# A change to a kernel

A Trainium2 kernel in Tile. Each change is traced through the code before it is run; then its result is given, and at the end why.

## The inputs

From the reference program:

~~~python
D_MODEL = 1024
BATCH = 1
SEQ = 256
DEPTH = 2
N_MIXERS = 2
HEAD_DIM = 64
N_HEADS = D_MODEL // HEAD_DIM
MIX_WIDTH = N_HEADS * HEAD_DIM
N_KV_A = max(1, N_HEADS // 8)
N_KV_B = max(1, N_HEADS // 4)
WINDOW = 128
MOBA_BLOCK = 256
MOBA_TOPK = 3
MOBA_Q_CHUNK = 16
ROPE_THETA = 10000.0
NORM_EPS = 1e-5
NEG = -1e30
N_LAYERS_A = (DEPTH + 1) // 2
N_LAYERS_B = DEPTH // 2
IN_A = 2 * MIX_WIDTH + 2 * N_KV_A * HEAD_DIM
IN_B = 2 * MIX_WIDTH + 2 * N_KV_B * HEAD_DIM
kernel_name = "hybrid_swa_sink_moba_gated"
_drawn_inputs = setup_inputs
def setup_inputs(seed: int = 0) -> dict:
    key = jax.random.key(seed)
    ks = jax.random.split(key, 7)
    x = jax.random.normal(ks[0], (BATCH, SEQ, D_MODEL), jnp.float32)
    norm_g = 1.0 + 0.02 * jax.random.normal(ks[1], (DEPTH, D_MODEL), jnp.float32)
    w_in_a = jax.random.normal(ks[2], (N_LAYERS_A, D_MODEL, IN_A), jnp.float32) * D_MODEL ** -0.5
    sinks_a = jax.random.normal(ks[3], (N_LAYERS_A, N_HEADS), jnp.float32)
    w_in_b = jax.random.normal(ks[4], (N_LAYERS_B, D_MODEL, IN_B), jnp.float32) * D_MODEL ** -0.5
    w_out = jax.random.normal(ks[5], (DEPTH, MIX_WIDTH, D_MODEL), jnp.float32) * MIX_WIDTH ** -0.5
    final_g = 1.0 + 0.02 * jax.random.normal(ks[6], (D_MODEL,), jnp.float32)
    return {"x": x, "norm_g": norm_g, "w_in_a": w_in_a, "sinks_a": sinks_a,
            "w_in_b": w_in_b, "w_out": w_out, "final_g": final_g}
def setup_inputs(seed=0):
    import zlib
    import numpy as np
    out = dict(_drawn_inputs(seed))
    spreads = {}
    factors = {'norm_g': 8.0, 'sinks_a': 3.151, 'final_g': 2.729}
    for name, (base, spread) in spreads.items():
        noise = np.random.default_rng([zlib.crc32(name.encode()), seed]).standard_normal(out[name].shape)
        drawn = base * np.exp(spread * noise) if base else spread * noise
        out[name] = __import__('jax').numpy.asarray(drawn.astype(out[name].dtype))
    for name, factor in factors.items():
        out[name] = (out[name] * factor).astype(out[name].dtype)
    return out
~~~

## The kernel

This version passes the check below.

~~~python
from contextlib import ExitStack
import numpy as np
import concourse.bass as bass
import concourse.tile as tile
from concourse import mybir
from concourse._compat import with_exitstack
F32 = mybir.dt.float32
F32R = mybir.dt.float32r
AF = mybir.ActivationFunctionType
OP = mybir.AluOpType
S, D, H, HD, P = 256, 1024, 16, 64, 128
KT = D // P
T = S // P
KS = 2
EPS = 1e-5
NEG = -1e30
@with_exitstack
def trunk(ctx: ExitStack, tc: tile.TileContext, xT, gv, sinks, consts, wkva, w, outT):
    nc = tc.nc
    const = ctx.enter_context(tc.tile_pool(name="const", bufs=1))
    wp = ctx.enter_context(tc.tile_pool(name="wp", bufs=4))
    act = ctx.enter_context(tc.tile_pool(name="act", bufs=1))
    work = ctx.enter_context(tc.tile_pool(name="work", bufs=2))
    psum = ctx.enter_context(tc.tile_pool(name="psum", bufs=2, space=bass.MemoryType.PSUM))
    h = const.tile([P, KT, S], F32)
    for i in range(2):
        nc.scalar.dma_start(h[:, 4 * i:4 * i + 4], xT[:, 4 * i:4 * i + 4])
    g = const.tile([P, 3, KT], F32)
    nc.scalar.dma_start(g, gv)
    cst = const.tile([P, 896], F32)
    nsink = const.tile([P, H], F32)
    ident = cst[:, 0:128]
    cs = cst[:, 128:384].rearrange("p (c t d) -> p c t d", c=2, t=T)
    mask = {0: cst[:, 640:896], 1: cst[:, 384:640]}
    m0 = cst[:, 768:896]
    chunks = []
    def load(src):
        n = src.shape[-1]
        t = []
        for i in range(KT // KS):
            r = wp.tile([P, KS, n], F32, name="wraw", bufs=4)
            nc.sync.dma_start(r, src[:, KS * i:KS * i + KS])
            t.append(r)
        chunks.append(t)
    def split(j):
        hi, lo = [], []
        for r in chunks[j]:
            n = r.shape[-1]
            a = wp.tile([P, KS, n], F32R, name="whi", bufs=6)
            b = wp.tile([P, KS, n], F32R, name="wlo", bufs=6)
            nc.scalar.activation(a, r, AF.Copy)
            nc.vector.tensor_sub(b, r, a.bitcast(F32))
            for k in range(KS):
                hi.append(a[:, k])
                lo.append(b[:, k])
        return hi, lo
    load(wkva)
    nc.scalar.dma_start(cst, consts)
    nc.scalar.dma_start(nsink, sinks)
    for j in range(w.shape[0]):
        load(w[j])
    ones = const.tile([P, 2], F32)
    nc.vector.memset(ones, 1.0)
    mhalf = const.tile([P, T], F32)
    nc.vector.memset(mhalf, -0.5)
    sink = const.tile([P, H], F32)
    nc.vector.tensor_copy(sink, nsink)
    nc.vector.tensor_scalar(nsink, sink, -1.0, None, op0=OP.mult)
    acc = {}
    def split_h(layer, k):
        hi = act.tile([P, S], F32R, name=f"hh{k}")
        lo = act.tile([P, S], F32R, name=f"hl{k}")
        gc = g[:, layer, k:k + 1]
        nc.scalar.activation(hi, h[:, k], AF.Copy, scale=gc)
        nc.vector.scalar_tensor_tensor(lo, h[:, k], gc, hi.bitcast(F32), op0=OP.mult, op1=OP.subtract)
        return hi, lo
    def square(layer, k):
        if k == 0:
            a = work.tile([P, S], F32, name="acc")
            nc.scalar.activation(a, h[:, k], AF.Square)
            acc[layer] = a
        else:
            q = work.tile([P, S], F32, name="sq")
            nc.scalar.activation(q, h[:, k], AF.Square)
            nc.gpsimd.tensor_add(acc[layer], acc[layer], q)
    def stats(layer):
        a = acc[layer]
        ps = psum.tile([P, T, 2], F32, name="mm", bufs=3)
        for t in range(T):
            nc.tensor.matmul(ps[:, t], a[:, t * P:(t + 1) * P], ones, start=True, stop=True)
        ms = work.tile([P, T], F32, name="ms")
        nc.vector.tensor_scalar(ms, ps[:, :, 0], 1.0 / D, EPS, op0=OP.mult, op1=OP.add)
        r = work.tile([P, T], F32, name="rstd")
        nc.gpsimd.tensor_tensor(r, ms, mhalf, op=OP.pow)
        pr = psum.tile([P, S], F32, name="mm", bufs=3)
        for t in range(T):
            nc.tensor.matmul(pr[:, t * P:(t + 1) * P], r[:, t:t + 1].to_broadcast([P, P]), ident,
                             start=True, stop=True)
        return r, pr
    hs = [(split_h(0, k), square(0, k))[0] for k in range(KT)]
    for layer in range(2):
        nkv = 2 if layer == 0 else 4
        per = H // nkv
        if layer == 0:
            jq, jz, jo = [1, 2], [3, 4], [5, 6]
            jkv = 0
        else:
            jkv, jq, jz, jo = 7, [8, 9], [10, 11], [12, 13]
        def proj(hw, t, n):
            hi, lo = hw
            ps = psum.tile([P, n], F32, name="mm", bufs=3)
            for k in range(KT):
                xh = hs[k][0][:, t * P:(t + 1) * P]
                xl = hs[k][1][:, t * P:(t + 1) * P]
                nc.tensor.matmul(ps, xh, hi[k], start=k == 0, stop=False)
                nc.tensor.matmul(ps, xh, lo[k], start=False, stop=False)
                nc.tensor.matmul(ps, xl, hi[k], start=False, stop=k == KT - 1)
            return ps
        hw = split(jkv)
        pkv = [proj(hw, t, 2 * nkv * HD) for t in range(T)]
        rstd, pr = stats(layer)
        rh = work.tile([P, S], F32, name="rh")
        nc.vector.tensor_scalar(rh, pr, 0.5, None, op0=OP.mult)
        csr = work.tile([P, 2, T, HD], F32, name="csr")
        for t in range(T):
            nc.vector.tensor_scalar(csr[:, :, t], cs[:, :, t], rstd[:, t:t + 1], None, op0=OP.mult)
        def rope(ps, t, n):
            pv = ps.rearrange("p (n d) -> p n d", d=HD)
            t1 = work.tile([P, n, HD], F32, name="t1")
            t2 = work.tile([P, n, HD], F32, name="t2")
            nc.vector.tensor_mul(t1, pv, csr[:, 0, t, None, :].to_broadcast([P, n, HD]))
            nc.vector.tensor_mul(t2, pv, csr[:, 1, t, None, :].to_broadcast([P, n, HD]))
            nc.vector.tensor_sub(t1[:, :, :32], t1[:, :, :32], t2[:, :, 32:])
            nc.vector.tensor_add(t1[:, :, 32:], t1[:, :, 32:], t2[:, :, :32])
            return t1
        vs = act.tile([P, T, nkv, HD], F32, name="vs")
        ks = act.tile([P, nkv, 2, S], F32R, name="ks")
        for t in range(T):
            ps = pkv[t]
            nc.scalar.activation(vs[:, t], ps[:, nkv * HD:].rearrange("p (n d) -> p n d", d=HD), AF.Copy,
                                 scale=rstd[:, t:t + 1])
            kr = rope(ps[:, :nkv * HD], t, nkv)
            kst = work.tile([P, nkv, 3, HD], F32R, name="kst")
            nc.scalar.activation(kst[:, :, 0], kr, AF.Copy)
            nc.vector.tensor_sub(kst[:, :, 1], kr, kst[:, :, 0].bitcast(F32))
            nc.gpsimd.tensor_copy(kst[:, :, 2], kst[:, :, 0].bitcast(F32))
            for n0 in range(0, nkv, 2):
                pt = psum.tile([P, 4, P], F32, name="tr")
                for n in range(2):
                    for f in range(2):
                        nc.tensor.transpose(pt[:, 2 * n + f],
                                            kst[:, n0 + n, f:f + 2].rearrange("p a d -> p (a d)").bitcast(F32), ident)
                nc.scalar.activation(ks[:, n0:n0 + 2, :, t * P:(t + 1) * P],
                                     pt.rearrange("p (n f) s -> p n f s", n=2), AF.Copy)
        gt = [(act.tile([P, S], F32R, name=f"gh{k}"), act.tile([P, S], F32R, name=f"gl{k}")) for k in range(KT)]
        sz = act.tile([P, KT, S], F32, name="sz")
        def q_part(c):
            hw = split(jq[c])
            qs = act.tile([P, 8, S], F32R, name="qs", bufs=2)
            for t in range(T):
                ps = proj(hw, t, 512)
                q = rope(ps, t, 8)
                qst = work.tile([P, 8, 2, HD], F32R, name="qst")
                nc.scalar.activation(qst[:, :, 0], q, AF.Copy)
                nc.gpsimd.tensor_sub(qst[:, :, 1], q, qst[:, :, 0].bitcast(F32))
                for n0 in range(0, 8, 4):
                    pt = psum.tile([P, 4, P], F32, name="tr")
                    for n in range(4):
                        nc.tensor.transpose(pt[:, n],
                                            qst[:, n0 + n].rearrange("p a d -> p (a d)").bitcast(F32), ident)
                    nc.scalar.activation(qs[:, n0:n0 + 4, t * P:(t + 1) * P], pt, AF.Copy)
            return qs
        def attn(c, b, qs):
            nk = (b + 1) * P
            mx = work.tile([P, 8], F32, name="mx")
            nm = work.tile([P, 8], F32, name="nm")
            rs = work.tile([P, 8], F32, name="rs")
            pT = [work.tile([P, 8, P], F32, name=f"pT{kt}") for kt in range(b + 1)]
            es = work.tile([P, 8], F32, name="es")
            for q4 in range(2):
                sm = work.tile([P, 4, nk], F32, name="sm")
                hsl = slice(4 * q4, 4 * q4 + 4)
                for n0 in range(0, 4, 2):
                    sc = psum.tile([P, 2, S], F32, name="sc")
                    for n in range(2):
                        hd = 4 * q4 + n0 + n
                        kv = (8 * c + hd) // per
                        for f in range(2):
                            nc.tensor.matmul(sc[:, n], qs[:, hd, b * P:(b + 1) * P], ks[:, kv, f],
                                             start=f == 0, stop=f == 1)
                    for n in range(2):
                        hd = 4 * q4 + n0 + n
                        nc.vector.tensor_tensor_reduce(
                            out=sm[:, n0 + n], in0=sc[:, n, :nk], in1=m0 if b == 0 else mask[layer], scale=1.0,
                            scalar=-3e38, op0=OP.add, op1=OP.max, accum_out=mx[:, hd:hd + 1])
                if layer == 0:
                    ns = nsink[:, 8 * c + 4 * q4:8 * c + 4 * q4 + 4]
                    nc.vector.scalar_tensor_tensor(nm[:, hsl], mx[:, hsl], -0.125, ns, op0=OP.mult, op1=OP.min)
                    nc.vector.tensor_add(es[:, hsl], nm[:, hsl], sink[:, 8 * c + 4 * q4:8 * c + 4 * q4 + 4])
                    nc.scalar.activation(es[:, hsl], es[:, hsl], AF.Exp)
                else:
                    nc.vector.tensor_scalar(nm[:, hsl], mx[:, hsl], -0.125, None, op0=OP.mult)
                for n in range(4):
                    hd = 4 * q4 + n
                    nc.scalar.activation(sm[:, n], sm[:, n], AF.Exp, bias=nm[:, hd:hd + 1], scale=0.125,
                                         accum_out=rs[:, hd:hd + 1])
                if layer == 0:
                    nc.vector.tensor_add(rs[:, hsl], rs[:, hsl], es[:, hsl])
                ri = work.tile([P, 4], F32, name="ri")
                nc.vector.reciprocal(ri, rs[:, hsl])
                nc.gpsimd.tensor_mul(sm, sm, ri[:, :, None].to_broadcast([P, 4, nk]))
                for kt in range(b + 1):
                    pt = psum.tile([P, 4, P], F32, name="tr")
                    for n in range(4):
                        nc.tensor.transpose(pt[:, n], sm[:, n, kt * P:(kt + 1) * P], ident)
                    if kt == 0:
                        nc.scalar.activation(pT[kt][:, hsl], pt, AF.Copy)
                    else:
                        nc.vector.tensor_copy(pT[kt][:, hsl], pt)
            po = psum.tile([P, 4, P], F32, name="o", bufs=1)
            nv = 8 // per if per < 8 else 1
            for v in range(nv):
                kv = (8 * c) // per + v
                np_ = 4 // nv
                for par in range(2):
                    for kt in range(b + 1):
                        nc.tensor.matmul(po[64 * par:64 * par + 64, v * np_:(v + 1) * np_], vs[:, kt, kv],
                                         pT[kt][:, v * per + par:(v + 1) * per:2], start=kt == 0, stop=kt == b)
            return po
        def zproj(c):
            hi, lo = split(jz[c])
            for f in range(4):
                ps = psum.tile([P, S], F32, name="mm", bufs=3)
                for k in range(KT):
                    wh = hi[k][:, f * P:(f + 1) * P]
                    wl = lo[k][:, f * P:(f + 1) * P]
                    nc.tensor.matmul(ps, wh, hs[k][0], start=k == 0, stop=False)
                    nc.tensor.matmul(ps, wh, hs[k][1], start=False, stop=False)
                    nc.tensor.matmul(ps, wl, hs[k][0], start=False, stop=k == KT - 1)
                z = work.tile([P, S], F32, name="z")
                th = work.tile([P, S], F32, name="th")
                nc.vector.tensor_mul(z, ps, rh)
                nc.scalar.activation(th, z, AF.Tanh)
                nc.vector.scalar_tensor_tensor(sz[:, 4 * c + f], th, 1.0, z, op0=OP.add, op1=OP.mult)
        def gate(c, b, po):
            gf = work.tile([P, 4, P], F32, name="gf")
            sl = slice(b * P, (b + 1) * P)
            nc.vector.tensor_mul(gf, po, sz[:, 4 * c:4 * c + 4, sl])
            for f in range(4):
                gh, gl = gt[4 * c + f]
                nc.scalar.activation(gh[:, sl], gf[:, f], AF.Copy)
                nc.vector.tensor_sub(gl[:, sl], gf[:, f], gh[:, sl].bitcast(F32))
        qs0 = q_part(0)
        qs1 = q_part(1)
        po = attn(0, 0, qs0)
        zproj(0)
        gate(0, 0, po)
        po = attn(0, 1, qs0)
        gate(0, 1, po)
        zproj(1)
        for b in range(T):
            po = attn(1, b, qs1)
            gate(1, b, po)
        nhs = []
        for c in range(2):
            hi, lo = split(jo[c])
            for f in range(4):
                dt = 4 * c + f
                ps = psum.tile([P, S], F32, name="mm", bufs=3)
                for k in range(KT):
                    wh = hi[k][:, f * P:(f + 1) * P]
                    wl = lo[k][:, f * P:(f + 1) * P]
                    nc.tensor.matmul(ps, wh, gt[k][0], start=k == 0, stop=False)
                    nc.tensor.matmul(ps, wh, gt[k][1], start=False, stop=False)
                    nc.tensor.matmul(ps, wl, gt[k][0], start=False, stop=k == KT - 1)
                nc.vector.tensor_add(h[:, dt], h[:, dt], ps)
                if layer == 0:
                    nhs.append(split_h(1, dt))
                square(layer + 1, dt)
        hs = nhs
    rstd, pr = stats(2)
    rb = work.tile([P, S], F32, name="rh")
    nc.vector.tensor_copy(rb, pr)
    for k in range(KT):
        o = act.tile([P, S], F32, name="of", tag=f"hh{k}")
        nc.vector.scalar_tensor_tensor(o, h[:, k], g[:, 2, k:k + 1], rb, op0=OP.mult, op1=OP.mult)
        nc.sync.dma_start(outT[:, k], o)
def _constants():
    pos = np.arange(S, dtype=np.float32)
    inv = (10000.0 ** (-np.arange(0, HD, 2) / HD)).astype(np.float32)
    ang = pos[:, None] * inv[None, :]
    c, s = np.cos(ang), np.sin(ang)
    tab = np.stack([np.concatenate([c, c], 1), np.concatenate([s, s], 1)])
    tab = tab.reshape(2, T, P, HD).transpose(2, 0, 1, 3).reshape(P, 2 * T * HD)
    i = np.arange(P)[:, None]
    j = np.arange(P)[None, :]
    low = np.where(j <= i, 0.0, NEG)
    upp = np.where(j > i, 0.0, NEG)
    return np.concatenate([np.eye(P), tab, np.zeros((P, P)), low, upp, low], 1).astype(np.float32)
def kernel(x, norm_g, w_in_a, sinks_a, w_in_b, w_out, final_g):
    import concourse.bacc as bacc
    from concourse.bass_utils import run_bass_kernel_spmd
    def pack(a):
        return a.reshape(KT, P, -1, 512).transpose(2, 1, 0, 3)
    def feat(a):
        return a.reshape(-1, KT, P).transpose(2, 0, 1)
    x, norm_g, w_in_a, sinks_a, w_in_b, w_out, final_g = map(
        np.asarray, (x, norm_g, w_in_a, sinks_a, w_in_b, w_out, final_g))
    wa, wb = w_in_a[0], w_in_b[0]
    arrays = {
        "xT": x[0].T.reshape(KT, P, S).transpose(1, 0, 2),
        "gv": np.concatenate([feat(norm_g), feat(final_g)], 1),
        "sinks": np.broadcast_to(sinks_a, (P, H)),
        "consts": _constants(),
        "wkva": wa[:, 1024:1280].reshape(KT, P, 256).transpose(1, 0, 2),
        "w": np.concatenate([pack(wa[:, :1024]), pack(wa[:, 1280:]), pack(w_out[0]), pack(wb[:, 1024:1536]),
                             pack(wb[:, :1024]), pack(wb[:, 1536:]), pack(w_out[1])]),
    }
    arrays = {k: np.ascontiguousarray(v) for k, v in arrays.items()}
    nc = bacc.Bacc("TRN2", target_bir_lowering=False, num_devices=1)
    args = [nc.dram_tensor(k, v.shape, mybir.dt.from_np(v.dtype), kind="ExternalInput").ap()
            for k, v in arrays.items()]
    args.append(nc.dram_tensor("outT", (P, KT, S), F32, kind="ExternalOutput").ap())
    with tile.TileContext(nc) as tc:
        trunk(tc, *args)
    r = run_bass_kernel_spmd(nc, [arrays], core_ids=[0])
    o = r.results[0]["outT"]
    return np.ascontiguousarray(o.transpose(1, 0, 2).reshape(D, S).T)[None]
~~~

## The check

Each version is built for the chip and then run in the instruction-level simulator with its race detector on. The run must end, and the outputs must be finite and agree with the reference within bounds. A version can fail by a data race, a semaphore race, a deadlock, NaN or inf, wrong values, a read of memory that it has not written, or a refusal by the build. The simulator fills memory that was never written with NaN and refuses most reads of bytes that still belong to an earlier tile. Tile gives a tile its slot at its first write; tiles of one tag take their slots in the order in which the code first writes them, while other ready work may be reordered; a deadlock over slots is found when the kernel is built.

## Change 1, to the kernel above

~~~diff
--- before.py
+++ after.py
@@ -1,4 +1,4 @@
-from contextlib import ExitStack
+from contextlib import ExitStack, contextmanager
 import numpy as np
 import concourse.bass as bass
 import concourse.tile as tile
@@ -12,6 +12,8 @@
 KT = D // P
 T = S // P
 KS = 2
+PRI = dict(skv=-8, kv=1, sq0=2, q0=5, sz0=8, z0=30, a00=20, a01=22, sq1=10, q1=40, a10=42, a11=44, sz1=41, z1=50,
+           so0=48, o0=60, so1=61, o1=70)
 EPS = 1e-5
 NEG = -1e30
 @with_exitstack
@@ -22,11 +24,17 @@
     act = ctx.enter_context(tc.tile_pool(name="act", bufs=1))
     work = ctx.enter_context(tc.tile_pool(name="work", bufs=2))
     psum = ctx.enter_context(tc.tile_pool(name="psum", bufs=2, space=bass.MemoryType.PSUM))
+    @contextmanager
+    def at(p):
+        old = tc.cur_priority
+        tc.cur_priority = int(p * 1000)
+        yield
+        tc.cur_priority = old
     h = const.tile([P, KT, S], F32)
-    for i in range(2):
-        nc.scalar.dma_start(h[:, 4 * i:4 * i + 4], xT[:, 4 * i:4 * i + 4])
     g = const.tile([P, 3, KT], F32)
     nc.scalar.dma_start(g, gv)
+    for i in range(4):
+        nc.scalar.dma_start(h[:, 2 * i:2 * i + 2], xT[:, 2 * i:2 * i + 2])
     cst = const.tile([P, 896], F32)
     nsink = const.tile([P, H], F32)
     ident = cst[:, 0:128]
@@ -75,19 +83,18 @@
         nc.vector.scalar_tensor_tensor(lo, h[:, k], gc, hi.bitcast(F32), op0=OP.mult, op1=OP.subtract)
         return hi, lo
     def square(layer, k):
-        if k == 0:
-            a = work.tile([P, S], F32, name="acc")
-            nc.scalar.activation(a, h[:, k], AF.Square)
-            acc[layer] = a
+        q = work.tile([P, S], F32, name="sq", bufs=4)
+        nc.scalar.activation(q, h[:, k], AF.Square)
+        if k < 6 and k % 3:
+            nc.gpsimd.tensor_add(acc[layer][-1], acc[layer][-1], q)
         else:
-            q = work.tile([P, S], F32, name="sq")
-            nc.scalar.activation(q, h[:, k], AF.Square)
-            nc.gpsimd.tensor_add(acc[layer], acc[layer], q)
+            acc.setdefault(layer, []).append(q)
     def stats(layer):
         a = acc[layer]
         ps = psum.tile([P, T, 2], F32, name="mm", bufs=3)
         for t in range(T):
-            nc.tensor.matmul(ps[:, t], a[:, t * P:(t + 1) * P], ones, start=True, stop=True)
+            for i in range(len(a)):
+                nc.tensor.matmul(ps[:, t], a[i][:, t * P:(t + 1) * P], ones, start=i == 0, stop=i == len(a) - 1)
         ms = work.tile([P, T], F32, name="ms")
         nc.vector.tensor_scalar(ms, ps[:, :, 0], 1.0 / D, EPS, op0=OP.mult, op1=OP.add)
         r = work.tile([P, T], F32, name="rstd")
@@ -97,15 +104,17 @@
             nc.tensor.matmul(pr[:, t * P:(t + 1) * P], r[:, t:t + 1].to_broadcast([P, P]), ident,
                              start=True, stop=True)
         return r, pr
-    hs = [(split_h(0, k), square(0, k))[0] for k in range(KT)]
+    hs = [split_h(0, k) for k in range(KT)]
+    for k in range(KT):
+        square(0, k)
     for layer in range(2):
         nkv = 2 if layer == 0 else 4
         per = H // nkv
         if layer == 0:
-            jq, jz, jo = [1, 2], [3, 4], [5, 6]
+            jq, jz, jo = [1, 3], [2, 4], [5, 6]
             jkv = 0
         else:
-            jkv, jq, jz, jo = 7, [8, 9], [10, 11], [12, 13]
+            jkv, jq, jz, jo = 7, [8, 10], [9, 11], [12, 13]
         def proj(hw, t, n):
             hi, lo = hw
             ps = psum.tile([P, n], F32, name="mm", bufs=3)
@@ -116,7 +125,9 @@
                 nc.tensor.matmul(ps, xh, lo[k], start=False, stop=False)
                 nc.tensor.matmul(ps, xl, hi[k], start=False, stop=k == KT - 1)
             return ps
-        hw = split(jkv)
+        with at(100 * layer + PRI["skv"]):
+            hw = split(jkv)
+        tc.cur_priority = int(1000 * (100 * layer + PRI["kv"]))
         pkv = [proj(hw, t, 2 * nkv * HD) for t in range(T)]
         rstd, pr = stats(layer)
         rh = work.tile([P, S], F32, name="rh")
@@ -155,7 +166,8 @@
         gt = [(act.tile([P, S], F32R, name=f"gh{k}"), act.tile([P, S], F32R, name=f"gl{k}")) for k in range(KT)]
         sz = act.tile([P, KT, S], F32, name="sz")
         def q_part(c):
-            hw = split(jq[c])
+            with at(B + PRI["sq%d" % c]):
+                hw = split(jq[c])
             qs = act.tile([P, 8, S], F32R, name="qs", bufs=2)
             for t in range(T):
                 ps = proj(hw, t, 512)
@@ -228,20 +240,22 @@
                                          pT[kt][:, v * per + par:(v + 1) * per:2], start=kt == 0, stop=kt == b)
             return po
         def zproj(c):
-            hi, lo = split(jz[c])
-            for f in range(4):
-                ps = psum.tile([P, S], F32, name="mm", bufs=3)
-                for k in range(KT):
-                    wh = hi[k][:, f * P:(f + 1) * P]
-                    wl = lo[k][:, f * P:(f + 1) * P]
-                    nc.tensor.matmul(ps, wh, hs[k][0], start=k == 0, stop=False)
-                    nc.tensor.matmul(ps, wh, hs[k][1], start=False, stop=False)
-                    nc.tensor.matmul(ps, wl, hs[k][0], start=False, stop=k == KT - 1)
-                z = work.tile([P, S], F32, name="z")
-                th = work.tile([P, S], F32, name="th")
-                nc.vector.tensor_mul(z, ps, rh)
-                nc.scalar.activation(th, z, AF.Tanh)
-                nc.vector.scalar_tensor_tensor(sz[:, 4 * c + f], th, 1.0, z, op0=OP.add, op1=OP.mult)
+            with at(B + PRI["sz%d" % c]):
+                hi, lo = split(jz[c])
+            with at(B + PRI["z%d" % c]):
+                for f in range(4):
+                    ps = psum.tile([P, S], F32, name="mm", bufs=3)
+                    for k in range(KT):
+                        wh = hi[k][:, f * P:(f + 1) * P]
+                        wl = lo[k][:, f * P:(f + 1) * P]
+                        nc.tensor.matmul(ps, wh, hs[k][0], start=k == 0, stop=False)
+                        nc.tensor.matmul(ps, wh, hs[k][1], start=False, stop=False)
+                        nc.tensor.matmul(ps, wl, hs[k][0], start=False, stop=k == KT - 1)
+                    z = work.tile([P, S], F32, name="z")
+                    th = work.tile([P, S], F32, name="th")
+                    nc.vector.tensor_mul(z, ps, rh)
+                    nc.scalar.activation(th, z, AF.Tanh)
+                    nc.vector.scalar_tensor_tensor(sz[:, 4 * c + f], th, 1.0, z, op0=OP.add, op1=OP.mult)
         def gate(c, b, po):
             gf = work.tile([P, 4, P], F32, name="gf")
             sl = slice(b * P, (b + 1) * P)
@@ -250,34 +264,43 @@
                 gh, gl = gt[4 * c + f]
                 nc.scalar.activation(gh[:, sl], gf[:, f], AF.Copy)
                 nc.vector.tensor_sub(gl[:, sl], gf[:, f], gh[:, sl].bitcast(F32))
-        qs0 = q_part(0)
-        qs1 = q_part(1)
-        po = attn(0, 0, qs0)
+        B = 100 * layer
+        def outp(c, last):
+            with at(B + PRI["so%d" % c]):
+                hi, lo = split(jo[c])
+            with at(B + PRI["o%d" % c]):
+                for dt in range(KT):
+                    ps = psum.tile([P, S], F32, name="mm", bufs=3)
+                    c0 = (dt % 4) * P
+                    for k in range(4):
+                        wh = hi[2 * k + dt // 4][:, c0:c0 + P]
+                        wl = lo[2 * k + dt // 4][:, c0:c0 + P]
+                        gh, gl = gt[4 * c + k]
+                        nc.tensor.matmul(ps, wh, gh, start=k == 0, stop=False)
+                        nc.tensor.matmul(ps, wh, gl, start=False, stop=False)
+                        nc.tensor.matmul(ps, wl, gh, start=False, stop=k == 3)
+                    nc.vector.tensor_add(h[:, dt], h[:, dt], ps)
+                    if last:
+                        if layer == 0:
+                            nhs.append(split_h(1, dt))
+                        square(layer + 1, dt)
+        def attn_c(c, qs):
+            for b in range(T):
+                with at(B + PRI["a%d%d" % (c, b)]):
+                    gate(c, b, attn(c, b, qs))
+        nhs = []
+        with at(B + PRI["q0"]):
+            qs0 = q_part(0)
         zproj(0)
-        gate(0, 0, po)
-        po = attn(0, 1, qs0)
-        gate(0, 1, po)
+        attn_c(0, qs0)
+        with at(B + PRI["q1"]):
+            qs1 = q_part(1)
         zproj(1)
-        for b in range(T):
-            po = attn(1, b, qs1)
-            gate(1, b, po)
-        nhs = []
-        for c in range(2):
-            hi, lo = split(jo[c])
-            for f in range(4):
-                dt = 4 * c + f
-                ps = psum.tile([P, S], F32, name="mm", bufs=3)
-                for k in range(KT):
-                    wh = hi[k][:, f * P:(f + 1) * P]
-                    wl = lo[k][:, f * P:(f + 1) * P]
-                    nc.tensor.matmul(ps, wh, gt[k][0], start=k == 0, stop=False)
-                    nc.tensor.matmul(ps, wh, gt[k][1], start=False, stop=False)
-                    nc.tensor.matmul(ps, wl, gt[k][0], start=False, stop=k == KT - 1)
-                nc.vector.tensor_add(h[:, dt], h[:, dt], ps)
-                if layer == 0:
-                    nhs.append(split_h(1, dt))
-                square(layer + 1, dt)
+        attn_c(1, qs1)
+        outp(0, False)
+        outp(1, True)
         hs = nhs
+    tc.cur_priority = 300000
     rstd, pr = stats(2)
     rb = work.tile([P, S], F32, name="rh")
     nc.vector.tensor_copy(rb, pr)
@@ -302,6 +325,10 @@
     from concourse.bass_utils import run_bass_kernel_spmd
     def pack(a):
         return a.reshape(KT, P, -1, 512).transpose(2, 1, 0, 3)
+    def pack_out(a):
+        return a.reshape(2, 4, P, 1024).transpose(0, 2, 1, 3).reshape(2, P, KT, 512)
+    def heads(q, z):
+        return np.stack([pack(q), pack(z)], 1).reshape(4, P, KT, 512)
     def feat(a):
         return a.reshape(-1, KT, P).transpose(2, 0, 1)
     x, norm_g, w_in_a, sinks_a, w_in_b, w_out, final_g = map(
@@ -313,8 +340,8 @@
         "sinks": np.broadcast_to(sinks_a, (P, H)),
         "consts": _constants(),
         "wkva": wa[:, 1024:1280].reshape(KT, P, 256).transpose(1, 0, 2),
-        "w": np.concatenate([pack(wa[:, :1024]), pack(wa[:, 1280:]), pack(w_out[0]), pack(wb[:, 1024:1536]),
-                             pack(wb[:, :1024]), pack(wb[:, 1536:]), pack(w_out[1])]),
+        "w": np.concatenate([heads(wa[:, :1024], wa[:, 1280:]), pack_out(w_out[0]), pack(wb[:, 1024:1536]),
+                             heads(wb[:, :1024], wb[:, 1536:]), pack_out(w_out[1])]),
     }
     arrays = {k: np.ascontiguousarray(v) for k, v in arrays.items()}
     nc = bacc.Bacc("TRN2", target_bir_lowering=False, num_devices=1)
~~~

### Trace

1. Hunks in order.
- Imports, `PRI` and `at(p)`: set `tc.cur_priority`; scheduling only.
- Loads: `g` first, `h` in four DMAs of two k-tiles.
- `square`: every k allocates `q` under tag `sq`, `bufs=4`; some are kept in the list `acc[layer]`, others are added into `acc[layer][-1]` on GpSimd. Tag `acc` goes away.
- `stats`: one accumulation group over `len(a)` tiles per t, in one `mm` PSUM tile.
- `hs`: all `split_h(0,k)`, then all `square(0,k)`.
- `jq`, `jz` become [1,3],[2,4] and [8,10],[9,11].
- Priorities around `split(jkv)`, `q_part`, `zproj`; new name `B`.
- New `outp(c,last)` and `attn_c`; order is q0, z0, attention 0, q1, z1, attention 1, `outp(0)`, `outp(1)`.
- Host: `pack_out`, `heads`, new `w` concatenation.

2. Loads. `h[:, 2*i:2*i+2]` for i=0..3 covers k 0-1, 2-3, 4-5, 6-7, so all eight k-tiles are written from the same slices of `xT`. `g` is still written before `split_h` reads it.

3. Slots of `sq`, run by hand for layer 0 with `if k < 6 and k % 3`.
- k=0: 0%3=0, kept. Slot A.
- k=1: 1%3=1, added into q0. Slot B, released after the add.
- k=2: added into q0. Slot C, released.
- k=3: kept. Three live at most so far; q3 holds one slot.
- k=4, k=5: added into q3, each takes one of the two slots not held and releases it after the add.
- k=6: `k < 6` false, kept. k=7: kept.
The list is [q0, q3, q6, q7], four tiles. Does a transient tile ever need a fifth slot? Tiles of the tag are first written in code order. At q6's first write the held tiles are q0 and q3, plus q4 and q5 until their adds finish. Those adds read q3 and q4 or q5, all already written, so they finish without waiting on q6. q6 then takes the third slot, q7 the fourth. The peak is 4 of 4. The sum is q0+q1+q2, q3+q4+q5, q6, q7, which covers all eight squares.

4. Release of the four kept tiles. They are read by the `stats(layer)` matmuls into `ps` of tag `mm`, `bufs=3`. In layer 0, `pkv` holds two `mm` slots until `rope`, which needs `rstd`. `ps` takes the third; `pr` waits for `ps` to be released by `ms = ps[:, :, 0]...`, and that read needs nothing later. `pr` is freed by the `rh` copy, after which `rope` frees `pkv`. No cycle forms, and none of these steps needs an `sq` slot.

For layer 1, `square(1, dt)` runs inside `outp(1, True)`. The layer 0 tiles were released by `stats(0)`, long before. Each `square(1, dt)` reads `h[:, dt]` after `tensor_add(h[:, dt], h[:, dt], ps)`, and that `ps` is released by the add itself, not by the square. `stats(1)` frees the four tiles before `square(2, dt)` in layer 1's `outp(1)`, and `stats(2)` reads the last four.

5. PSUM flags in `stats`. `ps` is [P,2,2] in one bank. For t=0: i=0 with start, i=1..3 accumulate. For t=1: start again at columns 2-3. The Trainium skill, page "PSUM — Partial Sum Buffer", states that a first matmul clears the written-bits of the bank but not its data, and that matmuls complete in program order. The warning concerns two open groups. Could the scheduler place t=1's start between t=0's matmuls? All eight write one tile at the same priority setting, in code order t=0 then t=1. t=1's i=0 needs only q0, while t=0's i=3 needs q7, so the risk is a reorder of t=1's start ahead of t=0's tail. Tile tracks same-bank accesses within a tensor and gives two TensorE instructions queue order, so t=0's group closes at `stop=i == len(a) - 1` before t=1 opens. After that its data is only read. This is the tightest point of the change.

6. Host packing of q and z. `pack(q)` gives (2,P,KT,512); `np.stack([...],1)` gives (2,2,P,KT,512), reshaped to [q0,z0,q1,z1]. `w` index j is chunk j+1: chunks 1-4 are q0,z0,q1,z1, chunks 5-6 out, chunk 7 kv, chunks 8-11 q0,z0,q1,z1, chunks 12-13 out. `jq=[1,3]`, `jz=[2,4]`, `[8,10]`, `[9,11]` match. The z width is 2304−1280=1024 in layer A and 2560−1536=1024 in layer B.

7. Chunk order against `wraw`, `bufs=4`. Loads are written in chunk order and `split` is called 0,1,2,3,4,5,6, then 7..13. The orders agree, so each raw tile is consumed as it arrives. `whi` and `wlo` have six slots with four tiles per chunk. A chunk's tiles are released by its own matmuls, which need `mm` slots written in the same code order. `split(jo[0])` can wait for z1's tiles; z1 needs `hs`, `rh` and `mm`. `split(jo[1])` waits on `outp(0)`, which needs `gt[0..3]` from attention 0. Every wait for a `whi` or `wlo` slot points backward in code order.

8. `pack_out` and `outp`. `w_out` rows are r = c·512 + k·128 + p. The reshape (2,4,P,1024), transpose to (c,p,k,1024) and reshape to (c,P,8,512) give index j = 2k + half, where the half is output columns half·512 onward. `hi[j]` is `a[:, k]` listed in j order. In `outp`, `hi[2*k + dt//4][:, c0:c0+P]` with `c0=(dt%4)*P`: dt=0,k=0 is j=0, columns 0-127; dt=5,k=2 is j=5, output columns 640-767; dt=7,k=3 is j=7, output columns 896-1023. The moving operand is `gt[4c+k]`, rows (4c+k)·128, which matches r. Each group has 12 matmuls, `start=k == 0` on the first and `stop=k == 3` on the last. `h[:, dt]` receives both halves, c=0 then c=1, ordered by its read-write chain. `split_h(1, dt)` and `square` run only under `last`, after the second add.

9. Reused names. `split_h(1, dt)` rewrites `hh{k}`, `hl{k}` (`bufs=1`); the last readers of the old `hs` are z1's matmuls, earlier in code. `gate(0,·)` reads `sz[:, 0:4]`, written by `zproj(0)` now placed before `attn_c(0)`; `gate(1,·)` reads `sz[:, 4:8]` after `zproj(1)`. The `o` tile (`bufs=1`) is freed by each `gate` before the next `attn` writes it. `B` and `nhs` are assigned before the first call that uses them. `qs` has two slots for two tiles.

10. Space. Before: `acc` 2×1 KiB plus `sq` 2×1 KiB per partition. After: `sq` 4×1 KiB. The total is unchanged, and no PSUM tag grows. Operands: the fp32 `stats` matmuls read SBUF, and GpSimd adds touch only SBUF. Priorities include −8000 for layer 0's `skv`; the Trainium skill does not say what range is allowed, and the lines that read `cur_priority` are not printed.

11. Weighing. No fault follows from the printed lines. The indices, slot counts and accumulation groups close. The riskiest new access is the four-tile accumulation into the shared `stats` bank, kept whole by code order and `start=i == 0, stop=i == len(a) - 1`. Next is the `sq` tag at exactly four of four, closed by `k < 6`. A residual possibility is wrong values from an interleaved group, or a slot deadlock under the new priorities. The version is expected to pass.

Verdict before the run: it passes the check (chance of passing: 72 in 100).

### Result

The version passed the check.

## Why change 1 passed

A near version deadlocked:

~~~text
DeadlockException: Deadlock detected!
Tile wraw_105 (needed by I-106, InstDMACopy from kernel.py::50) is waiting for a slot of tag 'wraw' (without tag= or offset=, a tile's tag is its name) of pool 'wp' (bufs=4); all of that tag's slots are held by wraw_101, wraw_103, wraw_97, wraw_99.
Tile o_801 (needed by I-802, InstMatmult from kernel.py::239) is waiting for a slot of tag 'o' (without tag= or offset=, a tile's tag is its name) of pool 'psum' (bufs=1); all of that tag's slots are held by o_706.
If the tiles on a line above must be live at the same time, raise bufs= for their tag or give some of them another tag.
  line 349, in kernel: with tile.TileContext(nc) as tc:
~~~

From that version to this one:

~~~diff
--- before.py
+++ after.py
@@ -112,8 +112,8 @@
         per = H // nkv
         if layer == 0:
-            jq, jz, jo = [1, 2], [3, 4], [5, 6]
+            jq, jz, jo = [1, 3], [2, 4], [5, 6]
             jkv = 0
         else:
-            jkv, jq, jz, jo = 7, [8, 9], [10, 11], [12, 13]
+            jkv, jq, jz, jo = 7, [8, 10], [9, 11], [12, 13]
         def proj(hw, t, n):
             hi, lo = hw
@@ -328,4 +328,6 @@
     def pack_out(a):
         return a.reshape(2, 4, P, 1024).transpose(0, 2, 1, 3).reshape(2, P, KT, 512)
+    def heads(q, z):
+        return np.stack([pack(q), pack(z)], 1).reshape(4, P, KT, 512)
     def feat(a):
         return a.reshape(-1, KT, P).transpose(2, 0, 1)
@@ -339,6 +341,6 @@
         "consts": _constants(),
         "wkva": wa[:, 1024:1280].reshape(KT, P, 256).transpose(1, 0, 2),
-        "w": np.concatenate([pack(wa[:, :1024]), pack(wa[:, 1280:]), pack_out(w_out[0]), pack(wb[:, 1024:1536]),
-                             pack(wb[:, :1024]), pack(wb[:, 1536:]), pack_out(w_out[1])]),
+        "w": np.concatenate([heads(wa[:, :1024], wa[:, 1280:]), pack_out(w_out[0]), pack(wb[:, 1024:1536]),
+                             heads(wb[:, :1024], wb[:, 1536:]), pack_out(w_out[1])]),
     }
     arrays = {k: np.ascontiguousarray(v) for k, v in arrays.items()}
~~~

The tightest place is the order of weight chunks. `load` fills tag `wraw` (`bufs=4`) with `KT // KS` = 4 tiles per chunk, in chunk order, so one chunk takes every slot until `split` reads it. The `whi` and `wlo` tiles are first written in code order, so `split` must be called in load order. This rule follows from the code and the check's slot rule.

The near version kept `jq, jz = [1, 2], [3, 4]` under the new call order `q_part(0)`, `zproj(0)`, `q_part(1)`, so it split chunks 1, 3, 2, 4. In the message, `wraw_105` (likely chunk 3's first tile) waits on `wraw_97`, `wraw_99`, `wraw_101` and `wraw_103` (likely chunk 2), whose `split` stands behind chunk 3's. `o_801` waiting on `o_706` likely follows from this: `gate` frees `po` only once `zproj(0)` has written `sz`. The build found the deadlock, so no program came out.

This version packs q0, z0, q1, z1 with `heads` and sets `[1, 3], [2, 4]` and `[8, 10], [9, 11]`, so the splits run 0 to 13 in order. The original kernel was safe with `[1, 2], [3, 4]` because it called both `q_part` before `zproj(0)`.

The trace in hindsight. Step 7 decided it: `split` order equals load order, with step 6 matching the indices. Step 11 ranked the `stats` bank first and left chunk order unranked.

Step 3, "Three live at most so far", is false: q0 to q3 can all hold slots before the adds finish, so four. Step 4, "after which `rope` frees `pkv`", holds as code order only, not as a dependency: `rope` needs `csr`, built from `rstd`, not the `rh` copy, and the `vs` copy also reads `pkv` before it is freed.

Step 5 rested on Tile's queue order to keep the t=0 group ahead of t=1; step 10 rested on unprinted priority code. Tile gives the two groups queue order only. The result shows that this build and its simulated run came out right on both points, not a general rule; a chip was not run.

To carry over. When a change reorders the consumers of weight chunks that stream through one tag, and one chunk fills all its slots, list the `split` calls in code order and check that they match the load order, host packing included.
